# A change to a kernel

A Trainium2 kernel in raw Bass. Each change is traced through the code before it is run; then its result is given, and at the end why.

## The inputs

From the reference program:

~~~python
D_MODEL = 1024
BATCH = 1
SEQ = 128
DEPTH = 2
DEC_BATCH = 1
DEC_SEQ = 512
PAST_LEN = 128
GRID_W = 64
MIX_WIDTH = D_MODEL
CONV_CH = D_MODEL // 4
HYENA_CH = D_MODEL // 4
FOURIER_CH = D_MODEL // 4
HEAD_DIM = 64
N_Q_HEADS = (D_MODEL // 4) // HEAD_DIM
N_KV_HEADS = N_Q_HEADS // 2
Q_PER_KV = N_Q_HEADS // N_KV_HEADS
ATT_CH = N_Q_HEADS * HEAD_DIM
IN_COLS = 2 * CONV_CH + 3 * HYENA_CH + FOURIER_CH + (N_Q_HEADS + 2 * N_KV_HEADS) * HEAD_DIM
CONV_WIDTH = 31
SHORT_WIDTH = 3
HYENA_ORDER = 2
HYENA_EMB = 33
HYENA_FFN = 64
HYENA_DECAY_TARGET = 1e-2
HYENA_FAST_PCT = 0.3
HYENA_SLOW_PCT = 1.5
HYENA_SHIFT = 0.05
WINDOW = 128
ATT_BLOCK = 128
ROPE_BASE = 10000.0
N_GROUPS = 4
EXPERTS_PER_GROUP = 8
N_EXPERTS = N_GROUPS * EXPERTS_PER_GROUP
TOP_K = 2
D_EXPERT = 256
MOE_BLOCK = 256
N_MOD = 6
EPS = 1e-6
NEG_INF = -1e30
kernel_name = "hybrid_prefix_diffusion_trunk_step"
~~~

The reference program's inputs, by name, type and shape:

~~~text
x_prompt: float32 [1, 128, 1024]
x_sample: float32 [1, 512, 1024]
cache_k: float32 [1, 2, 128, 2, 64]
cache_v: float32 [1, 2, 128, 2, 64]
c: float32 [1, 1024]
c_ctx: float32 [1024]
ada_w: float32 [2, 1024, 6144]
ada_b: float32 [2, 6144]
norm1_g: float32 [2, 1024]
norm2_g: float32 [2, 1024]
w_in: float32 [2, 1024, 2048]
conv_dw_w: float32 [2, 31, 256]
conv_dw_b: float32 [2, 256]
conv_ln_g: float32 [2, 256]
conv_ln_b: float32 [2, 256]
hy_short_w: float32 [2, 3, 768]
hy_short_b: float32 [2, 768]
hy_fw1: float32 [2, 33, 64]
hy_fb1: float32 [2, 64]
hy_freq1: float32 [2, 64]
hy_fw2: float32 [2, 64, 64]
hy_fb2: float32 [2, 64]
hy_freq2: float32 [2, 64]
hy_fw3: float32 [2, 64, 1024]
hy_fb3: float32 [2, 1024]
hy_d: float32 [2, 2, 256]
attn_sink: float32 [2, 4]
w_out: float32 [2, 1024, 1024]
router_coarse_w: float32 [2, 1024, 4]
router_coarse_b: float32 [2, 4]
router_fine_w: float32 [2, 1024, 32]
router_fine_b: float32 [2, 32]
exp_gate: float32 [2, 32, 1024, 256]
exp_up: float32 [2, 32, 1024, 256]
exp_down: float32 [2, 32, 256, 1024]
norm_f_g: float32 [1024]
~~~

## The kernel

This version passes the check below. Parts that the changes do not touch are left out, as marked.

~~~python
import numpy as np
import concourse.bass as bass
from concourse import mybir
from contextlib import ExitStack
F32 = mybir.dt.float32
I32 = mybir.dt.int32
U32 = mybir.dt.uint32
ALU = mybir.AluOpType
ACT = mybir.ActivationFunctionType
AX = mybir.AxisListType
P = 128
D = 1024
KC = D // P
LS, LP = 512, 128
T = LS + LP
NT = T // P
DEPTH = 2
CH = 256
TAPS = 31
PAD = TAPS // 2
# ... lines 21 to 24 left out
NG, EPG, NE, FE = 4, 8, 32, 256
# ... lines 26 to 35 left out
NSTAT = NE - 2 * SLOTS
UNIT = 2 * D
# ... lines 38 to 40 left out
ROWS = TAPS + 3 + 9 + 3 + 2
R_DWB, R_LNG, R_LNB, R_SW, R_SB, R_HD = TAPS, TAPS + 1, TAPS + 2, TAPS + 3, TAPS + 12, TAPS + 15
def constants():
# ... lines 44 to 60 left out
    c["mix_s"] = f(tile_rows(np.concatenate([np.cos(g), np.sin(g)], axis=1) / np.sqrt(LS * CH)))
# ... lines 62 to 91 left out
def trunk(nc, io, out):
    ctx = ExitStack()
    with ctx:
# ... lines 95 to 98 left out
        def at(base, off, *dims):
            n = int(np.prod(dims))
            v = base[:, off:off + n]
            if len(dims) == 1:
                return v
            names = "abcde"[:len(dims)]
            return v.rearrange("p (" + " ".join(names) + ") -> p " + " ".join(names),
                               **{x: d for x, d in zip(names[1:], dims[1:])})
        X = sb("X", [P, NT, D])
        hT = sb("hT", [P, KC, T])
        yT = sb("yT", [P, KC, T])
        ring = sb("ring", [P, 6, UNIT])
        fwd_s = sb("fwd_s", [P, 4, LS])
        inv_s = sb("inv_s", [P, 4, LS])
        mix_s = sb("mix_s", [P, 4, LS])
# ... lines 114 to 157 left out
        hflat = hT[:, :, :].rearrange("p k t -> p (k t)")
# ... lines 159 to 178 left out
        u = ([yT[:, 2 + c, :] for c in range(2)] + [at(ring[:, 5, :], i * T, T) for i in range(3)]
# ... lines 180 to 185 left out
        kspec = at(hflat, 0, 2, NT, CH)
        yspec = at(hflat, 2560, 2, NT, CH)
# ... lines 188 to 191 left out
        fbase = [work, hflat]
# ... lines 193 to 195 left out
        h2 = [at(work, 3072, T), at(hflat, 3 * T, T)]
        ek = [at(iflat, 1024, 2, 2, CH), at(hflat, 0, 2, 2, CH)]
        evod = [at(b, 2560, NT, 2, CH) for b in (yflat, hflat)]
# ... lines 199 to 219 left out
        nfb = at(hflat, 2 * UNIT, D)
        units = [ring[:, i, :] for i in range(6)] + [v.rearrange("p q t -> p (q t)") for v in (inv_s, mix_s, fwd_s)] \
            + [hflat[:, i * UNIT:(i + 1) * UNIT] for i in range(2)]
# ... lines 223 to 226 left out
        def rt(*dims):
            o = R[0]
            R[0] += int(np.prod(dims))
            return at(work, 3072 + o, *dims)
# ... lines 231 to 237 left out
        def kept(*dims):
            o = R[0]
            R[0] += int(np.prod(dims))
            return at(route, o, *dims)
# ... lines 242 to 253 left out
        before = kept(NT + 1, NE)
# ... lines 255 to 287 left out
        ps = ctx.enter_context(nc.psum_tensor("ps", [P, 8, 512], F32))
# ... lines 289 to 302 left out
        w_full = [sem(f"w_full{b}") for b in range(4)]
        a_full = [sem(f"a_full{b}") for b in range(2)]
        a_used = sem("a_used")
# ... lines 306 to 313 left out
        st_dg = sem("st_dg")
# ... lines 315 to 317 left out
        h_act = sem("h_act")
        h_dve = sem("h_dve")
        cv_mm = sem("cv_mm")
        cv_sig = sem("cv_sig")
        cv_glu = sem("cv_glu")
        cv_tap = sem("cv_tap")
# ... lines 324 to 365 left out
        k_out = sem("k_out")
# ... lines 367 to 408 left out
        y_mm = sem("y_mm")
# ... lines 410 to 430 left out
        yc_in = [sem(f"yc_in{t}") for t in range(NT)]
        yc_half = sem("yc_half")
        yc_sum = sem("yc_sum")
        x_new = sem("x_new")
        out_st = sem("out_st")
        y_fin = sem("y_fin")
        per_layer = {s.num: n for s, n in (
# ... lines 438 to 444 stand in the diff
            (at_t, 20), (at_te, 20), (at_pv, 5), (at_o, 20), (yd_ok, 5),
            (hy_lay, 3), (hy_phase, 2), (hy_sine, 2), (hy_f, 10), (hy_raw, 10), (hy_abs, 10), (hy_eo, 10), (hy_norm, 2),
            (hy_rn, 2), (hy_k, 6), (hy_es, 4), (hy_kd, 4), (hy_ke, 2), (hy_sum, 14), (k_out, 32), (k_in, 32),
            (hy_u, 7), (hy_u1, 7), (hy_uc, 7), (hy_zt, 4), (hy_z, 4), (hy_dz, 4), (hy_fz, 10), (hy_ez, 4),
            (hy_y, 6), (hy_inv, 4), (hy_zn, 4),
            (gate_out, 64), (gate_in, 48), (wo_mm, 10), (x_mid, 20), (hs_mm, 10), (hs_ev, 10),
            (hs_st[0], 48), (hs_st[1], 32), (ro_mm, 5), (ro_lg, 5), (ro_sub, 2), (ro_exp, 2), (ro_oh, NT), (ro_rank, NT), (ro_tab, 1),
            (ro_1h, NT), (ro_tb, 3 * NT), (ro_tok, 2), (ro_w, 1), (ro_wm, 2),
            (ro_ox, 2 * NT),
            (xg_in[0], 8 * NSTAT), (xg_in[1], 8 * NSTAT), (y_out[0], 8 * NSTAT - 16), (y_out[1], 8 * NSTAT - 16),
            (xt_mm, NSTAT), (xe_ok, NSTAT), (g_mm, NSTAT), (sg_ok, NSTAT), (hm_ok, NSTAT), (ht_mm, NSTAT),
            (he_ok, NSTAT), (y_mm, NSTAT), (ye_ok, NSTAT - 1),
            *((s, 16) for s in yc_in), (yc_half, 16), (yc_sum, 5), (x_new, 5))}
        def nth(l, s, n):
            return per_layer[s.num] * l + n
        CONV_U, FOUR_U, ATT_U, HY_U, OUT_U = 0, 2, 3, 5, 8
        def wbuf(j, *dims):
            return at(ring[:, j % 4, :], 0, *dims)
        def w_count(l, j):
            return 16 * (2 + 3 * l + j // 4) + 16 * ((j % 4 == 3) * l + (j == OUT_U + 3)) + l * 32 * uses(0, j % 4, NSTAT) \
                + 16 * l * apos[32:40].count(j % 4)
# ... lines 466 to 471 left out
        def gu_sem(l, n):
            return (w_full + a_full[1:])[slot_of(l, n)]
        def dn_sem(l, n):
            return (wd_full + [a_full[0], const_in, x_in])[slot_of(l, n)]
        def gu_count(l, n):
            q = slot_of(l, n)
            earlier = w_count(l, OUT_U + q) if q < 4 else 16 * len([p for p in apos if p >= 5])
            return earlier + 32 * uses(l, q, n + 1)
        def dn_count(l, n):
# ... lines 481 to 494 stand in the diff
        def a_free(p):
            if p in (25, 41):
                return p - 1
            before_ = [n for n in range(p) if apos[n] == apos[p]]
            return before_[-1] + 1 if before_ else 0
        def norm_event(l, n, t):
            return 10 * l + 5 * n + t
        GRP = ((0, LS), (LS, T))
        def tap(m, j):
            r = R_SW + 3 * j + m // 2
            return prmT[:, m % 2, r:r + 1]
        def of_tile(t):
            return slice(t // 2 + 256 * (t % 2), 256 * (t % 2) + 256, 2) if t < 4 else slice(LS, T)
        block = ctx.enter_context(nc.Block())
        def filter_parameters(eng, l):
            for dst, src in (
# ... lines 511 to 519 left out
                eng.dma_start(dst, src).then_inc(fpar_in, 16)
        @block.sync
        def _(sp):
            def table(dst, name, done):
                full = dst[:, :] if len(dst.shape) == 2 else dst[:, :, :]
                sp.dma_start(full, io["c_" + name]).then_inc(done, 16)
            def ada_piece(p):
                l, b, k = p // 24, p % 24 // 8, p % 8
                if a_free(p):
                    sp.wait_ge(a_used, a_free(p))
                sp.dma_start(abuf(p, UNIT), io["ada_w"][l].rearrange("(p k) n -> p k n", k=KC)[:, k, UNIT * b:UNIT * (b + 1)]) \
                    .then_inc(a_sem(p), 16)
            def in_unit(l, j):
# ... lines 533 to 547 stand in the diff
                if j == 0:
                    sp.wait_ge(at_mm, nth(l, at_mm, 5))
                else:
                    sp.wait_ge(hy_u, nth(l, hy_u, 2 * j + 1))
                if j == 3:
                    w = io["w_out"][l][3 * CH:4 * CH, :].rearrange("(g r d) n -> g d r n", g=2, r=2)
                    for g in range(2):
                        sp.dma_start(wbuf(OUT_U + j, 2, D)[g * HD:(g + 1) * HD], w[g]).then_inc(w_full[j % 4], 16)
                    return
                w = io["w_out"][l].rearrange("(i p) n -> p i n", p=P)
                sp.dma_start(wbuf(OUT_U + j, 2, D), w[:, 2 * j:2 * j + 2, :]).then_inc(w_full[j % 4], 16)
            def spectra(l, o):
                sp.wait_ge(k_out, 16 * (2 * l + o + 1))
                sp.dma_start(kspec.rearrange("p q t c -> p (q t c)"), K_dram[2 * l + o]).then_inc(k_in, 16)
            def half_turns(l):
                sp.wait_ge(at_ev, nth(l, at_ev, 6))
                sp.wait_ge(cv_glu, nth(l, cv_glu, 2))
# ... lines 565 to 570 left out
            def gate_rows(l, dst):
                sp.wait_ge(gate_out, nth(l, gate_out, 32))
                src = G_dram[l, 0].rearrange("(a g) h c -> a (g h c)", a=1).to_broadcast([P, 2 * D])
                sp.dma_start(dst.rearrange("p g d -> p (g d)"), src).then_inc(gate_in, 16)
# ... lines 575 to 577 left out
            sp.dma_start(X[:, 4, :], io["x_prompt"][0]).then_inc(x_in, 16)
            for dst, name in ((win, "win"), (fwd_s, "fwd_s"), (fwd_p, "fwd_p")):
                table(dst, name, win_in)
            for p in range(8):
                ada_piece(p)
            for l in range(DEPTH):
                if l == 0:
                    in_unit(l, 0)
# ... lines 586 to 596 stand in the diff
                    for dst, name in ((rope, "rope"), (inv_p, "inv_p"), (iota_, "iota")):
                        table(dst, name, tab_in)
                    for p in range(8, 18):
                        ada_piece(p)
                    sp.wait_ge(hy_kd, 4)
                    table(inv_s, "inv_s", tab_in)
                in_unit(l, 4)
                in_unit(l, 5)
                if l == 0:
                    for p in range(18, 23):
                        ada_piece(p)
                in_unit(l, 6)
                if l == 0:
                    ada_piece(23)
                ada_piece(24 + 16 * l)
                half_turns(l)
                in_unit(l, 7)
                out_unit(l, 0)
                sp.wait_ge(fo_a, nth(l, fo_a, 4))
                ada_piece(25 + 16 * l)
# ... lines 617 to 622 left out
                ada_piece(26 + 16 * l)
                ada_piece(27 + 16 * l)
                sp.wait_ge(hy_y, nth(l, hy_y, 3))
                spectra(l, 1)
                for p in range(28, 32):
                    ada_piece(p + 16 * l)
# ... lines 629 to 636 left out
                def gate_up_next(n):
                    gate_up_in(n, l * NE + n, gu_sem(l, n) if n < NSTAT else d_wg[n % SLOTS])
                def down_next(n):
                    down_in(n, l * NE + n, dn_sem(l, n) if n < NSTAT else d_wd[n % SLOTS])
# ... lines 641 to 644 left out
                sp.wait_ge(a_used, 32 + 16 * l)
                sp.wait_ge(hy_zn, nth(l, hy_zn, 4))
                for q in range(2):
                    sp.wait_ge(w_full[q], w_count(l, OUT_U + q))
# ... lines 649 to 673 left out
                for n in range(4 + l, NSTAT + SLOTS):
                    if n == NSTAT and l > 0:
# ... lines 676 to 678 left out
                    sp.wait_ge(y_mm, nth(l, y_mm, slot_before(l, n) + 1))
                    down_next(n)
                sp.wait_ge(ro_tab, l + 1)
                turns = sp.value_load(nturn[0:1, 0:1], min_val=SLOTS, max_val=(NBLK - NSTAT) // SLOTS)
                with sp.Fori(1, turns) as j:
                    for s in range(SLOTS):
                        e = sp.value_load(ebi[0:1, bass.ds(j * SLOTS + (s + NSTAT), 1)], min_val=0, max_val=NE - 1)
                        sp.wait_ge(d_g, j * SLOTS + (s - 1))
# ... lines 687 to 692 stand in the diff
                for s in range(SLOTS):
                    sp.wait_ge(y_out[s], nth(l + 1, y_out[s], 0))
                    sp.wait_ge(d_yout[s], turns * 16 + 16)
                sp.wait_ge(d_xe, turns * SLOTS + 1)
                yrow = Y_dram.rearrange("(t p k) d -> t p (k d)", p=P, k=TOPK)
                for t in range(NT):
                    if t == 0:
                        sp.dma_start(ycomb[0][:, 0, :], yrow[0][:, 0:D]).then_inc(yc_half, 16)
# ... lines 701 to 713 stand in the diff
                    sp.wait_ge(over_done, 4 * (l + 1))
                    sp.sem_clear(over_range)
                    sp.sem_inc(over_clear)
            for t in range(NT):
                sp.wait_ge(y_fin, t + 1)
                dst = out["y_sample"][0, t * P:(t + 1) * P, :] if t < 4 else out["y_prompt"][0]
                sp.dma_start(dst, X[:, t, :]).then_inc(out_st, 16)
# ... lines 721 to 723 left out
        def _(pool):
            def parameters(l):
                for dst, src in (
                        (prm[0:TAPS, :], io["conv_dw_w"][l]),
# ... lines 728 to 738 left out
                    pool.dma_start(dst, src).then_inc(par_in, 16)
# ... lines 740 to 767 left out
            for l in range(DEPTH):
                for q, part in enumerate((2, 5)):
# ... lines 770 to 777 left out
            pool.wait_ge(h_act, NT)
            pool.wait_ge(h_dve, NT)
            for k in range(KC):
                pool.tensor_scalar(hT[:, k, LS:T], hT[:, k, LS:T], gain[:, 0, 0, k, 1:2], mods[:, 0, 0, k, 1:2],
# ... lines 782 to 784 left out
            for l in range(DEPTH):
                pool.wait_ge(k_out, 32 * (l + 1))
# ... lines 787 to 818 left out
                for n in range(NSTAT):
# ... lines 820 to 822 left out
                    if n + SLOTS == NSTAT and l > 0:
                        pool.wait_ge(over_clear, l)
                    gather_rows(s, tabs[:, 0, n + SLOTS:n + SLOTS + 1], xg_in[s] if n + SLOTS < NSTAT else d_xg[s])
                    if n + 1 < NSTAT:
# ... lines 827 to 829 left out
                    scatter_rows(s, tabs[:, 1, n:n + 1], y_out[s] if n + SLOTS < NSTAT else d_yout[s])
# ... lines 831 to 836 left out
                turns = pool.value_load(nturn[0:1, 0:1], min_val=SLOTS, max_val=(NBLK - NSTAT) // SLOTS)
                with pool.Fori(0, turns) as j:
                    for s in range(SLOTS):
# ... lines 840 to 843 left out
                        pool.tensor_copy(icol[:, s, 0:1], tabs[:, 0, bass.ds(j * SLOTS + (SLOTS + s + NSTAT), 1)])
                        pool.tensor_copy(icol[:, s, 1:2], tabs[:, 1, bass.ds(j * SLOTS + (s + NSTAT), 1)]).then_inc(d_ic, 1)
# ... lines 846 to 864 left out
        def _(pe):
            mm = nc.tensor.matmul
            tr = nc.tensor.transpose
            def ada(p):
                l, b, k = p // 24, p % 24 // 8, p % 8
                if k == 0 and p:
                    pe.wait_ge(row_ev, 3 * l + b)
                    pe.wait_ge(mods_ok, nth(l, mods_ok, (0, 3, 5)[b]))
                pe.wait_ge(a_sem(p), a_count(p))
                w = abuf(p, UNIT)
                for g in range(4):
                    last = mm(ps[32 * g:32 * g + 32, 5, :], c_act[:, k, :], w[:, 512 * g:512 * g + 512],
                              start=(k == 0), stop=(k == KC - 1))
                last.then_inc(a_used, 1)
# ... lines 879 to 943 left out
            def columns_of_x(l, n, t, banks):
                e = norm_event(l, n, t)
                pe.wait_ge(xn_ok, e + 1)
                rows = ycomb[t][:, 1, :] if l and n == 0 else xn[t % 2]
                for q in range(2):
                    for i in range(4):
                        k, dst = 4 * q + i, ps[:, banks[q], i * P:(i + 1) * P]
                        last = tr(dst, rows[:, k * P:(k + 1) * P], ident)
                    last.then_inc(n_mm, 1)
# ... lines 953 to 955 left out
            ada(0)
# ... lines 957 to 961 left out
            for t in range(2):
                columns_of_x(0, 0, t, ((0, 1), (2, 3))[t % 2])
            ada(1)
# ... lines 965 to 967 left out
            for t in range(2, NT):
                pe.wait_ge(h_act, t - 1)
                pe.wait_ge(h_dve, t - 1)
                columns_of_x(0, 0, t, ((0, 1), (2, 3))[t % 2])
                filter_rows(0, 0, t)
                ada(t)
            for p in range(5, KC):
                ada(p)
# ... lines 976 to 1015 stand in the diff
                w = wbuf(FOUR_U, KC, CH)
                pe.wait_ge(cv_glu, nth(l, cv_glu, 2))
                for t in range(NT):
                    for k in range(KC):
                        last = mm(ps[:, t, 0:CH], hT[:, k, of_tile(t)], w[:, k, :], start=(k == 0), stop=(k == KC - 1))
                    last.then_inc(fo_x, 1)
                    if t == 0:
                        ada_columns(l, 1)
                    elif l == 0:
                        ada(15 + t)
# ... lines 1026 to 1028 left out
                for c in range(2):
                    for e in range(2):
                        for t in range(2):
                            last = mm(ps[:, (6, 7, 0, 3)[2 * c + e], :], fX[:, 2 * e + t, c:CH:2], mix_s[:, 2 * e + t, :],
                                      start=(t == 0), stop=(t == 1))
                        last.then_inc(fo_a, 1)
                        if l == 0:
                            ada(20 + 2 * c + e)
                for c in range(2):
                    mm(ps[:, 1 + c, 0:CH], fX[:, 4, c:CH:2], mix_p[:, 0, :], start=True, stop=True).then_inc(fo_a, 1)
                pe.wait_ge(w_full[3], w_count(l, ATT_U))
                pe.wait_ge(w_full[0], w_count(l, ATT_U + 1))
                wa = [wbuf(ATT_U + h, 4, 512) for h in range(2)]
                pe.wait_ge(fo_ae, nth(l, fo_ae, 6))
                for m, bank, col in ((0, 0, 0), (1, 1, 0), (2, 4, P)):
                    if m == 2:
                        pe.wait_ge(at_ev, nth(l, at_ev, 2))
                    for k in range(KC):
                        lhs = wa[k // 4][:, k % 4, m * P:(m + 1) * P]
                        mm(ps[:, bank, :], lhs, hT[:, k, 0:LS], start=(k == 0), stop=(k == KC - 1))
                        last = mm(ps[:, (2, 3, 2)[m], col:col + LP], lhs, hT[:, k, LS:T], start=(k == 0), stop=(k == KC - 1))
# ... lines 1050 to 1052 left out
                for t in range(4):
                    for k in range(KC):
                        last = mm(ps[:, 6, t * P:(t + 1) * P], hT[:, k, t * P:(t + 1) * P], wa[k // 4][:, k % 4, 384:512],
                                  start=(k == 0), stop=(k == KC - 1))
                last.then_inc(at_mm, 1)
                for k in range(KC):
                    last = mm(ps[:, 7, 0:256], hT[:, k, LS:T], wa[k // 4][:, k % 4, 256:512], start=(k == 0), stop=(k == KC - 1))
# ... lines 1060 to 1069 left out
                pe.wait_ge(cv_tap, nth(l, cv_tap, 2 * TAPS))
# ... lines 1071 to 1075 left out
                for j in range(3):
                    pe.wait_ge(w_full[(HY_U + j) % 4], w_count(l, HY_U + j))
                wh = [wbuf(HY_U + j, KC, 256) for j in range(3)]
                def hyena_tile(m, k0, k1):
                    if m and k0 == 0:
                        pe.wait_ge(hy_uc, nth(l, hy_uc, m + 1))
                    for k in range(k0, k1):
                        last = mm(ps[:, 7, :], wh[m // 2][:, k, m % 2 * P:(m % 2 + 1) * P], hT[:, k, 0:LS],
# ... lines 1084 to 1086 left out
                for m in range(6):
                    for k in range(KC):
                        last = mm(ps[:, (3, 6)[m // 4], m % 4 * P:(m % 4 + 1) * P], wh[m // 2][:, k, m % 2 * P:(m % 2 + 1) * P],
                                  hT[:, k, LS:T], start=(k == 0), stop=(k == KC - 1))
# ... lines 1091 to 1121 left out
                for i in range(NT):
# ... lines 1123 to 1137 left out
                    for t in range(nk):
                        for kv in range(2):
                            if i == 4:
                                v = vtok[:, 4, kv * HD:(kv + 1) * HD]
                            elif t == 0:
# ... lines 1143 to 1151 left out
                for o in range(2):
# ... lines 1153 to 1159 left out
                    ada(24 + 16 * l + 4 * o)
# ... lines 1161 to 1173 left out
                    ada(25 + 16 * l + 4 * o)
                    for c in range(2):
# ... lines 1176 to 1186 left out
                        ada(26 + 16 * l + 4 * o + c)
                pe.wait_ge(hy_zn, nth(l, hy_zn, 4))
                pe.wait_ge(ya_ok, nth(l, ya_ok, 4))
                for j in range(4):
                    pe.wait_ge(w_full[j], w_count(l, OUT_U + j))
                wo = [wbuf(OUT_U + j, 2, D) for j in range(4)]
                def router(t):
                    e = norm_event(l, 1, t)
                    pe.wait_ge(h_act, e + 1)
                    pe.wait_ge(h_dve, e + 1)
                    for k in range(KC):
                        last = mm(ps[:, 1, 36 * t:36 * t + 36], hT[:, k, t * P:(t + 1) * P], wr[:, k, :],
# ... lines 1199 to 1211 left out
                def rows_of_h(t):
                    for q in range(2):
                        for i in range(4):
                            last = tr(ps[:, 2 + q, i * P:(i + 1) * P], hT[:, 4 * q + i, t * P:(t + 1) * P], ident)
# ... lines 1216 to 1219 left out
                for t in range(NT):
                    for h in range(2):
# ... lines 1222 to 1231 left out
                        if h == 0 and t >= 1:
                            if t >= 2:
                                pe.wait_ge(hs_ev, nth(l, hs_ev, 2 * (t - 1)))
                            elif l == 0:
                                pe.wait_ge(mods_ok, nth(1, mods_ok, 3))
                            columns_of_x(l, 1, t - 1, (2, 3))
# ... lines 1238 to 1245 left out
                columns_of_x(l, 1, NT - 1, (4, 1))
# ... lines 1247 to 1290 left out
                for n in range(NSTAT):
# ... lines 1292 to 1295 left out
                    if l + 1 < DEPTH:
                        if n == 4:
                            filter_first(l + 1)
                        elif n == 6:
                            filter_second(l + 1)
                        elif 8 <= n < 8 + NT:
                            filter_rows(l + 1, 0, n - 8)
                        elif n in (14, 15):
                            filter_spectrum(l + 1, 0, n - 14)
                        elif n == 16:
                            filter_rest(l + 1, 0)
                        elif 17 <= n < 17 + NT:
                            filter_rows(l + 1, 1, n - 17)
                        elif n in (22, 23):
                            filter_spectrum(l + 1, 1, n - 22)
                        elif n == 24:
                            filter_rest(l + 1, 1)
                        elif n == 26:
# ... lines 1314 to 1324 left out
                    if n + 1 < NSTAT:
# ... lines 1326 to 1340 left out
                    down(s, n).then_inc(y_mm, 1)
                pe.wait_ge(ro_tab, l + 1)
                turns = pe.value_load(nturn[0:1, 0:1], min_val=SLOTS, max_val=(NBLK - NSTAT) // SLOTS)
                with pe.Fori(0, turns) as j:
                    for s in range(SLOTS):
# ... lines 1346 to 1348 left out
                        gate_up(s, NSTAT + s).then_inc(d_g, 1)
# ... lines 1350 to 1356 left out
                        hidden_in(s).then_inc(d_ht, 1)
                        pe.wait_ge(d_he, i)
                        pe.wait_ge(d_wd[s], j * 16 + 16)
                        pe.wait_ge(d_ye, i)
                        down(s, NSTAT + s).then_inc(d_y, 1)
                pe.wait_ge(d_ye, turns * SLOTS + 1)
                if l + 1 < DEPTH:
# ... lines 1364 to 1377 stand in the diff
            def scaled_rows(l, n, t):
                act.wait_ge(st_dg, norm_event(l, n, t) + 1)
                rows = ycomb[t][:, 1, :] if l and n == 0 else xn[t % 2]
                A(rows, X[:, t, :], ACT.Copy, scale=stat[:, 2, n, t:t + 1]).then_inc(xn_ok, 1)
            def statistics(l, n, t, out_):
                e = norm_event(l, n, t)
                A(out_, X[:, t, :], ACT.Square, accum_out=stat[:, 0, n, t:t + 1]).then_inc(st_sq, 1)
                act.wait_ge(st_sq, e + 1)
                A(stat[:, 1, n, t:t + 1], stat[:, 0, n, t:t + 1], ACT.Sqrt, bias=epsc[:, :], scale=1.0 / D).then_inc(st_rt, 1)
            def modulate(l, n, t, bank):
                e = norm_event(l, n, t)
                g = 0 if t < 4 else 1
                act.wait_ge(n_mm, 2 * e + 1)
                for i in range(4):
                    last = A(hT[:, i, t * P:(t + 1) * P], ps[:, bank, i * P:(i + 1) * P], ACT.Identity,
                             scale=gain[:, l, n, i, g:g + 1], bias=mods[:, l, 2 * n, i, g:g + 1])
                last.then_inc(h_act, 1)
            def ada_rows(l, b):
                act.wait_ge(a_used, 24 * l + 8 * b + 8)
# ... lines 1397 to 1413 left out
            def filter_store(l, o):
                fo = 2 * l + o
                if fo:
                    act.wait_ge(k_out, 16 * fo)
# ... lines 1418 to 1421 left out
                act.dma_start(K_dram[fo], knew.rearrange("p q t c -> p (q t c)")).then_inc(k_out, 16)
            for q, name in enumerate(("c", "c_ctx")):
# ... lines 1424 to 1430 left out
            def raw_rows(t):
                act.wait_ge(n_mm, 2 * t + 1)
                A(hT[:, 0:4, t * P:(t + 1) * P], ps[:, (0, 2)[t % 2], :].rearrange("p (k t) -> p k t", k=4), ACT.Copy).then_inc(h_act, 1)
# ... lines 1434 to 1436 left out
            scaled_rows(0, 0, 0)
            scaled_rows(0, 0, 1)
# ... lines 1439 to 1442 left out
            scaled_rows(0, 0, 2)
            filter_abs(0, 0, 1)
            raw_rows(2)
            scaled_rows(0, 0, 3)
            filter_abs(0, 0, 2)
            raw_rows(3)
            scaled_rows(0, 0, 4)
# ... lines 1450 to 1455 left out
            act.wait_ge(h_act, NT)
            act.wait_ge(h_dve, NT)
            for k in range(KC):
                A(hT[:, k, 0:LS], hT[:, k, 0:LS], ACT.Identity, scale=gain[:, 0, 0, k, 0:1],
# ... lines 1460 to 1463 left out
            for l in range(DEPTH):
                for c in range(2):
# ... lines 1466 to 1468 left out
                    elif l == 0:
                        for t in range(2, NT):
                            filter_abs(0, 1, t)
                        filter_even(0, 1, 0)
                        filter_even(0, 1, 1)
                    act.wait_ge(cv_mm, nth(l, cv_mm, 2 * c + 1))
                    A(sig[:, c, 0:LS], ps[:, 2 + c, :], ACT.Sigmoid).then_inc(cv_sig, 1)
                if l == 0:
# ... lines 1477 to 1483 stand in the diff
                for t in range(NT):
                    act.wait_ge(fo_x, nth(l, fo_x, t + 1))
                    A(fX[:, t, :], ps[:, t, 0:CH], ACT.Copy).then_inc(fo_xe, 1)
                act.wait_ge(k_out, 32 * (l + 1))
                for c in range(2):
                    for e in range(2):
                        act.wait_ge(fo_a, nth(l, fo_a, 2 * c + e + 1))
# ... lines 1491 to 1582 left out
                for t in range(NT):
                    act.wait_ge(x_mid, nth(l, x_mid, 4 * t + 4))
                    if t >= 2:
                        act.wait_ge(n_mm, 2 * norm_event(l, 1, t - 2) + 2)
                    statistics(l, 1, t, xn[t % 2])
                    scaled_rows(l, 1, t)
# ... lines 1589 to 1592 left out
                    modulate(l, 1, t, 2 if t < NT - 1 else 4)
# ... lines 1594 to 1608 left out
                for n in range(NSTAT):
# ... lines 1610 to 1612 left out
                    if n + 1 < NSTAT:
# ... lines 1614 to 1620 left out
                    if l + 1 < DEPTH:
                        if n == 5:
                            filter_sine(l + 1, 0)
                        elif n == 7:
                            filter_sine(l + 1, 1)
                        elif 8 <= n < 8 + NT:
                            filter_abs(l + 1, 0, n - 8)
                        elif n in (14, 15):
                            filter_even(l + 1, 0, n - 14)
                        elif n == 16:
                            filter_store(l + 1, 0)
                        elif 17 <= n < 17 + NT:
                            filter_abs(l + 1, 1, n - 17)
                        elif n in (22, 23):
                            filter_even(l + 1, 1, n - 22)
                        elif n == 24:
                            filter_store(l + 1, 1)
                act.wait_ge(ro_tab, l + 1)
                turns = act.value_load(nturn[0:1, 0:1], min_val=SLOTS, max_val=(NBLK - NSTAT) // SLOTS)
                with act.Fori(0, turns) as j:
                    for s in range(SLOTS):
                        act.wait_ge(d_g, j * SLOTS + (s + 1))
                        A(sg[BR:P, s, :], ps[0:BR, 1, 0:FE], ACT.Silu).then_inc(d_sg, 1)
                        act.wait_ge(d_xt, j * SLOTS + (s + 2))
                        rows_out(1 - s).then_inc(d_xe, 1)
# ... lines 1646 to 1659 stand in the diff
            chain = [0]
            def step(ins):
                chain[0] += 1
                ins.then_inc(dchain, 1)
                dve.wait_ge(dchain, chain[0])
            def bc(ap, n):
                return ap.rearrange("p (a b) -> p a b", b=1).to_broadcast([P, ap.shape[1], n])
            def row(ap, n):
                return ap.rearrange("p (b a) -> p b a", b=1).to_broadcast([P, n, ap.shape[1]])
            def root(l, n, t):
                e = norm_event(l, n, t)
                dve.wait_ge(st_rt, e + 1)
                return V.reciprocal(stat[:, 2, n, t:t + 1], stat[:, 1, n, t:t + 1])
            def modulate(l, n, t, bank):
                e = norm_event(l, n, t)
                g = 0 if t < 4 else 1
                dve.wait_ge(n_mm, 2 * e + 2)
                for i in range(4):
                    last = V.tensor_scalar(hT[:, 4 + i, t * P:(t + 1) * P], ps[:, bank, i * P:(i + 1) * P],
                                           gain[:, l, n, 4 + i, g:g + 1], mods[:, l, 2 * n, 4 + i, g:g + 1], ALU.mult, ALU.add)
                last.then_inc(h_dve, 1)
# ... lines 1681 to 1686 left out
            def gate_row(l, b):
                r0 = 0 if b == 1 else 64
                dve.wait_ge(a_used, 24 * l + 8 * b + 8)
# ... lines 1690 to 1737 left out
            def filter_sums(l, o, f):
                fo = 2 * l + o
                if fo and f == 0:
                    dve.wait_ge(k_out, 16 * fo)
# ... lines 1742 to 1755 left out
            def raw_rows(t):
                dve.wait_ge(n_mm, 2 * t + 2)
                V.tensor_copy(hT[:, 4:8, t * P:(t + 1) * P], ps[:, (1, 3)[t % 2], :].rearrange("p (k t) -> p k t", k=4)) \
                    .then_inc(h_dve, 1)
            dve.wait_ge(const_in, 32)
            filter_sine(0, 0)
            for t in range(NT):
                root(0, 0, t).then_inc(st_dg, 1)
# ... lines 1764 to 1780 left out
            for l in range(DEPTH):
# ... lines 1782 to 1792 left out
                for c in range(2):
                    dve.wait_ge(cv_sig, nth(l, cv_sig, c + 1))
                    dve.wait_ge(cv_mm, nth(l, cv_mm, 2 * c + 2))
                    V.tensor_tensor(glu[:, c, PAD:PAD + LS], ps[:, c, :], sig[:, c, 0:LS], ALU.mult)
                dve.wait_ge(cv_sig, nth(l, cv_sig, 3))
                for c in range(2):
                    V.tensor_tensor(glu[:, c, 2 * PAD + LS:2 * PAD + T], ps[:, 4, c * P:(c + 1) * P], sig[:, c, LS:T],
                                    ALU.mult).then_inc(cv_glu, 1)
                if l == 0:
                    small_parameters(0)
                dve.wait_ge(cv_glu, nth(l, cv_glu, 2))
                dve.wait_ge(par_ev, 3 * (l + 1))
                for j in range(TAPS):
                    if j == 3 or j == 18 and l == 0:
                        conditioning(l, 1 if j == 3 else 2)
                    for c in range(2):
                        if j == 0:
                            V.tensor_scalar(acc[:, c, :], glu[:, c, j:j + CONV], prmT[:, c, j:j + 1],
                                            prmT[:, c, R_DWB:R_DWB + 1], ALU.mult, ALU.add).then_inc(cv_tap, 1)
                        else:
                            dve.wait_ge(cv_tap, nth(l, cv_tap, 2 * j + c - 1))
                            V.scalar_tensor_tensor(out=acc[:, c, :], in0=glu[:, c, j:j + CONV], scalar=prmT[:, c, j:j + 1],
                                                   in1=acc[:, c, :], op0=ALU.mult, op1=ALU.add).then_inc(cv_tap, 1)
                dve.wait_ge(tab_in, 112 + 96 * l)
                dve.wait_ge(at_rot, nth(l, at_rot, 64))
                dve.wait_ge(cv_tap, nth(l, cv_tap, 2 * TAPS))
# ... lines 1819 to 1824 left out
                def outer_tap(m, which, src, dst):
                    n = src.shape[-1]
                    a, b = (1, 0) if which == 0 else (0, 1)
                    return V.scalar_tensor_tensor(out=dst[:, a:n - b], in0=src[:, b:n - a], scalar=tap(m, which),
                                                  in1=dst[:, a:n - b], op0=ALU.mult, op1=ALU.add)
# ... lines 1830 to 1958 left out
                def place(t):
# ... lines 1960 to 1973 left out
                for t in range(NT):
# ... lines 1975 to 1982 left out
                    if t:
                        modulate(l, 1, t - 1, 3)
                    if t >= 2:
                        place(t - 2)
                    residual(t, 1)
                    if t < NT - 1:
                        root(l, 1, t).then_inc(st_dg, 1)
                choose_group(NT - 2)
                root(l, 1, NT - 1).then_inc(st_dg, 1)
                modulate(l, 1, NT - 1, 1)
                choose_experts(NT - 2)
                place(NT - 2)
# ... lines 1995 to 2000 left out
                place(NT - 1)
# ... lines 2002 to 2018 left out
                def overflow_experts():
# ... lines 2020 to 2032 left out
                    step(V.tensor_scalar(nturn[:, 1:2], cum[:, NE - 1:NE], float(NE - NSTAT + 1), None, ALU.add))
# ... lines 2034 to 2079 left out
                for n in range(NSTAT):
# ... lines 2081 to 2092 left out
                    if n + 1 == NSTAT and l > 0:
                        dve.wait_ge(over_clear, l)
                    dve.wait_ge(y_mm, nth(l, y_mm, n + 1))
                    if n >= SLOTS:
                        dve.wait_ge(y_out[s], nth(l, y_out[s], 16 * (n // SLOTS)))
                    V.tensor_tensor(ye[:, s, :], ps[:, 3, :], geff[:, s, :], ALU.mult) \
                        .then_inc(ye_ok if n + 1 < NSTAT else d_ye, 1)
                    if l + 1 < DEPTH:
                        if n == 4:
                            filter_sine(l + 1, 0)
                        elif n == 6:
                            filter_sine(l + 1, 1)
                        elif 8 <= n < 8 + NT:
# ... lines 2106 to 2108 left out
                        elif n in (14, 15):
                            filter_sums(l + 1, 0, n - 14)
                        elif n == 16:
                            filter_norm(l + 1, 0)
                        elif 17 <= n < 17 + NT:
                            filter_window(l + 1, 1, n - 17)
                        elif n in (22, 23):
                            filter_sums(l + 1, 1, n - 22)
                        elif n == 24:
                            filter_norm(l + 1, 1)
                        elif n == 26:
# ... lines 2120 to 2122 left out
                    elif n == 5:
                        overflow_blocks()
                    elif 11 <= n < 11 + 2 * NT:
                        overflow_entries(n - 11)
                    elif n == 23:
                        overflow_tables()
                dve.wait_ge(ro_tab, l + 1)
                turns = dve.value_load(nturn[0:1, 0:1], min_val=SLOTS, max_val=(NBLK - NSTAT) // SLOTS)
                with dve.Fori(0, turns) as j:
                    for s in range(SLOTS):
                        i = j * SLOTS + (s + 1)
                        V.tensor_copy(wcol[:, s, :], wsl[:, :, bass.ds(j * SLOTS + (s + NSTAT), 1)]).then_inc(d_gf, 1)
# ... lines 2135 to 2147 left out
                        dve.wait_ge(d_yout[s], j * 16 + 16)
                        dve.sem_inc(nop)
                        dve.wait_ge(d_gf, j * (3 * SLOTS) + (3 * s + 3))
                        V.tensor_tensor(ye[:, s, :], ps[:, 3, :], geff[:, s, :], ALU.mult).then_inc(d_ye, 1)
                if l + 1 < DEPTH:
                    dve.sem_inc(over_done)
                for t in range(NT + 2):
                    if t < NT:
# ... lines 2156 to 2167 stand in the diff
                        V.scalar_tensor_tensor(out=X[:, i, :], in0=X[:, i, :], scalar=stat[:, 2, 0, i:i + 1], in1=nfb,
                                               op0=ALU.mult, op1=ALU.mult).then_inc(y_fin, 1)
                    if l + 1 == DEPTH and 1 <= t <= NT:
                        step(root(DEPTH, 0, t - 1))
                    if t < NT:
                        if t == 0:
# ... lines 2174 to 2179 stand in the diff
          "exp_down norm_f_g").split()
OUTPUTS = {"y_prompt": (1, LP, D), "y_sample": (1, LS, D), "state_k": (1, DEPTH, LP, 2, HD),
           "state_v": (1, DEPTH, LP, 2, HD)}
def program(nc, arrays):
    io = {}
    for name, a in arrays.items():
        io[name] = nc.dram_tensor("in_" + name, a.shape, mybir.dt.from_np(a.dtype), kind="ExternalInput").ap()
# ... lines 2187 to 2197 left out
~~~

## The check

Each version is built for the chip and then run in the instruction-level simulator with its race detector on. The run must end, and the outputs must be finite and agree with the reference within bounds. A version can fail by a data race, a semaphore race, a deadlock, NaN or inf, wrong values, a read of memory that it has not written, or a refusal by the build. The simulator fills memory that was never written with NaN and refuses most reads of bytes that still belong to an earlier tile.

## Change 1, to the kernel above

~~~diff
--- before.py
+++ after.py
@@ -438,7 +438,7 @@
             (a_used, 24), (row_ev, 3), (ada_t, 3), (mods_ok, 8), (par_ev, 3),
             (fpar_in, 128), (par_in, 224),
             (st_sq, 10), (st_rt, 10), (st_dg, 10), (n_mm, 20), (h_act, 10), (h_dve, 10),
-            (cv_mm, 4), (cv_sig, 3), (cv_glu, 2), (cv_tap, 2 * TAPS),
+            (cv_mm, 5), (cv_sig, 3), (cv_glu, 2), (cv_tap, 2 * TAPS),
             (ln_mm, 1), (ln_ctr, 2), (ln_sq, 2), (ln_var, 1), (ln_rt, 2), (ln_out, 2), (ya_ok, 4),
             (fo_x, 5), (fo_xe, 5), (fo_a, 6), (fo_ae, 6), (fo_ac, 4), (fo_be, 2), (fo_b, 2), (yc_ok, 2),
             (at_mm, 5), (at_ev, 8), (at_rot, 64), (at_rope, 3), (kv_out, 32), (at_s, 20), (at_max, 5), (at_exp, 20),
@@ -481,14 +481,14 @@
             q = slot_of(l, n)
             earlier = (0, 0, 16 * len([p for p in apos[:32 + 16 * l] if p == 4]), 32, 64)[q] + 16 * l * uses(0, q, NSTAT)
             return earlier + 16 * uses(l, q, n + 1)
-        apos = [(4, 5, 0, 1, 2, 3)[p] if p < 6 else (4, 6)[p % 2] if 24 <= p < 32 or p >= 40 else 2 + p % 2 if p in (34, 35)
-                else 4 + p % 2 for p in range(24 * DEPTH)]
+        apos = [(4, 5, 0, 1, 2, 3)[p] if p < 6 else (4, 6)[p % 2] if 24 <= p < 32 or p >= 40
+                else (3, 9, 4, 5, 3, 4, 5, 3)[p - 32] if p >= 32 else 4 + p % 2 for p in range(24 * DEPTH)]
         def abuf(p, *dims):
-            return at(ring[:, apos[p], :] if apos[p] < 6 else mix_s.rearrange("p q t -> p (q t)"), 0, *dims)
+            return at(ring[:, apos[p], :] if apos[p] < 6 else hflat if apos[p] == 9 else mix_s.rearrange("p q t -> p (q t)"), 0, *dims)
         def a_sem(p):
             return w_full[apos[p]] if apos[p] < 4 else a_full[min(apos[p], 5) - 4]
         def a_count(p):
-            if p >= 32 and apos[p] < 4:
+            if p >= 32 and apos[p] == 3:
                 return w_count(1, apos[p]) - 16 - 16 * apos[p:40].count(apos[p]) + 16
             return 16 * (len([n for n in range(p) if min(apos[n], 5) == min(apos[p], 5)]) + 1) \
                 + 16 * (p >= 32 and apos[p] == 4) * uses(0, 2, NSTAT)
@@ -533,15 +533,15 @@
                 lo, n, k0, k1 = {0: (0, 512, 0, 4), 1: (0, 512, 4, 8), 2: (1280, 256, 0, 8), 3: (1536, 512, 0, 4),
                                  4: (1536, 512, 4, 8), 5: (512, 256, 0, 8), 6: (768, 256, 0, 8), 7: (1024, 256, 0, 8)}[j]
                 if j in (4, 5):
-                    sp.wait_ge(cv_mm, nth(l, cv_mm, 4))
+                    sp.wait_ge(cv_mm, nth(l, cv_mm, 5))
                 elif j == 6:
                     sp.wait_ge(fo_x, nth(l, fo_x, 5))
                 elif j == 7:
                     sp.wait_ge(at_mm, nth(l, at_mm, 5))
                 elif l == 0:
                     sp.wait_ge(a_used, 3 + j)
-                elif j in (2, 3):
-                    sp.wait_ge(a_used, 33 + j)
+                elif j == 3:
+                    sp.wait_ge(a_used, 40)
                 w = io["w_in"][l].rearrange("(k p) n -> p k n", p=P)
                 sp.dma_start(wbuf(j, k1 - k0, n), w[:, k0:k1, lo:lo + n]).then_inc(w_full[j % 4], 16)
             def out_unit(l, j):
@@ -586,11 +586,10 @@
                     in_unit(l, 1)
                     for dst, name in ((mix_p, "mix_p"), (mix_c, "mix_c"), (mix_s, "mix_s")):
                         table(dst, name, tab_in)
-                in_unit(l, 2)
+                if l == 0:
+                    in_unit(l, 2)
                 in_unit(l, 3)
                 if l > 0:
-                    ada_piece(38)
-                    ada_piece(39)
                     table(mix_s, "mix_s", tab_in)
                     table(inv_s, "inv_s", tab_in)
                 if l == 0:
@@ -687,6 +686,13 @@
                         gate_up_in(NSTAT + s, l * NE + e, d_wg[s])
                         sp.wait_ge(d_y, j * SLOTS + (s - 1))
                         down_in(NSTAT + s, l * NE + e, d_wd[s])
+                if l + 1 < DEPTH:
+                    sp.wait_ge(y_mm, nth(l, y_mm, NSTAT))
+                    in_unit(l + 1, 0)
+                    in_unit(l + 1, 1)
+                    ada_piece(32)
+                    sp.wait_ge(k_out, 16 * 2 * DEPTH)
+                    ada_piece(33)
                 if l + 1 == DEPTH:
                     sp.dma_start(nfb, io["norm_f_g"].rearrange("(a d) -> a d", a=1).to_broadcast([P, D])).then_inc(tab_in, 16)
                 sp.wait_ge(k_out, 16 * 2 * DEPTH)
@@ -701,13 +707,12 @@
                         sp.dma_start(ycomb[0][:, 1, :], yrow[0][:, D:2 * D]).then_inc(yc_in[0], 16)
                         continue
                     sp.dma_start(ycomb[t].rearrange("p k d -> p (k d)"), yrow[t]).then_inc(yc_in[t], 16)
-                    if l + 1 < DEPTH and t:
-                        ada_piece(31 + t)
+                    if l + 1 < DEPTH and t < NT - 1:
+                        ada_piece(33 + t)
                 if l + 1 < DEPTH:
-                    in_unit(l + 1, 0)
-                    in_unit(l + 1, 1)
-                    ada_piece(36)
-                    ada_piece(37)
+                    in_unit(l + 1, 2)
+                    for p in range(37, 40):
+                        ada_piece(p)
                     for dst, name in ((rope, "rope"), (mix_c, "mix_c"), (mix_p, "mix_p"), (inv_p, "inv_p")):
                         table(dst, name, tab_in)
                 if l + 1 < DEPTH:
@@ -976,40 +981,61 @@
             filter_spectrum(0, 0, 0)
             ada_columns(0, 0)
             for l in range(DEPTH):
+                wc = [wbuf(CONV_U + h, 4, 512) for h in range(2)]
+                def conv_tile(t):
+                    for n, m in enumerate((2, 0, 3, 1)):
+                        for k in range(KC):
+                            dst = ps[:, m, t * P:(t + 1) * P] if t < NT - 1 else ps[:, 4, m * P:(m + 1) * P]
+                            last = mm(dst, wc[k // 4][:, k % 4, m * P:(m + 1) * P], hT[:, k, t * P:(t + 1) * P],
+                                      start=(k == 0), stop=(k == KC - 1))
+                        if t == NT - 2 or t == NT - 1 and n == 3:
+                            last.then_inc(cv_mm, 1)
+                def tile_modulated(t):
+                    pe.wait_ge(h_act, norm_event(l, 0, t + 1))
+                    pe.wait_ge(h_dve, norm_event(l, 0, t + 1))
                 if l:
-                    pe.wait_ge(h_act, norm_event(l, 0, NT))
-                    pe.wait_ge(h_dve, norm_event(l, 0, NT))
+                    ada(32)
+                    ada(33)
+                    columns_of_x(l, 0, 0, (6, 7))
+                    ada(34)
+                    pe.wait_ge(w_full[0], w_count(l, CONV_U))
+                    pe.wait_ge(w_full[1], w_count(l, CONV_U + 1))
+                    for t in range(1, NT):
+                        tile_modulated(t - 1)
+                        columns_of_x(l, 0, t, (6, 7))
+                        conv_tile(t - 1)
+                        ada(34 + t)
+                    tile_modulated(NT - 1)
+                    conv_tile(NT - 1)
+                    ada(39)
                 else:
                     pe.wait_ge(mods_ok, 3)
-                pe.wait_ge(w_full[0], w_count(l, CONV_U))
-                pe.wait_ge(w_full[1], w_count(l, CONV_U + 1))
-                wc = [wbuf(CONV_U + h, 4, 512) for h in range(2)]
-                for c in range(2):
+                    pe.wait_ge(w_full[0], w_count(l, CONV_U))
+                    pe.wait_ge(w_full[1], w_count(l, CONV_U + 1))
+                for c in range(2 if l == 0 else 0):
                     for m in (2 + c, c):
                         for k in range(KC):
-                            if l == 0 and m == 2:
+                            if m == 2:
                                 pe.wait_ge(hm_act, k + 1)
                                 pe.wait_ge(set_up, 3 + k)
                             lhs = wc[k // 4][:, k % 4, m * P:(m + 1) * P]
                             mm(ps[:, m, :], lhs, hT[:, k, 0:LS], start=(k == 0), stop=(k == KC - 1))
                             last = mm(ps[:, 4, m * P:(m + 1) * P], lhs, hT[:, k, LS:T], start=(k == 0), stop=(k == KC - 1))
                             if k == KC - 1:
-                                last.then_inc(cv_mm, 1)
+                                last.then_inc(cv_mm, 1 + (m == 1))
                             place = 4 * (2 * c + (m < 2)) + k // 2
-                            if l == 0 and k % 2 and place == 0:
+                            if k % 2 and place == 0:
                                 filter_spectrum(0, 0, 1)
-                            elif l == 0 and k % 2 and place == 2:
+                            elif k % 2 and place == 2:
                                 filter_rest(0, 0)
-                            elif l == 0 and k % 2 and 0 <= place - 4 < NT:
+                            elif k % 2 and 0 <= place - 4 < NT:
                                 filter_rows(0, 1, place - 4)
-                            elif l == 0 and k % 2 and place in (10, 12):
+                            elif k % 2 and place in (10, 12):
                                 filter_spectrum(0, 1, place // 2 - 5)
-                            elif l == 0 and k % 2 and place == 14:
+                            elif k % 2 and place == 14:
                                 filter_rest(0, 1)
-                            if l == 0 and k % 4 == 3:
+                            if k % 4 == 3:
                                 ada(8 + place // 2)
-                            elif l and k == KC - 1 and place in (3, 7):
-                                ada(38 + place // 4)
                 if l == 0:
                     small_parameters(0)
                 pe.wait_ge(w_full[2], w_count(l, FOUR_U))
@@ -1364,14 +1390,6 @@
                     pe.sem_inc(over_done)
                     pe.wait_ge(hy_ke, 2 * (l + 2))
                     pe.wait_ge(par_ev, 3 * (l + 2))
-                    for t in range(NT):
-                        e = norm_event(l + 1, 0, t)
-                        if t >= 2:
-                            pe.wait_ge(h_act, e - 1)
-                            pe.wait_ge(h_dve, e - 1)
-                        columns_of_x(l + 1, 0, t, ((0, 1), (2, 3))[t % 2])
-                        for p in ((), (32,), (33, 34), (35,), (36, 37))[t]:
-                            ada(p)
         @block.scalar
         def _(act):
             A = nc.scalar.activation
@@ -1477,7 +1495,7 @@
                     filter_store(0, 1)
                 else:
                     ada_rows(1, 1)
-                act.wait_ge(cv_mm, nth(l, cv_mm, 4))
+                act.wait_ge(cv_mm, nth(l, cv_mm, 5))
                 A(sig[:, :, LS:T], ps[:, 4, 2 * P:4 * P].rearrange("p (c t) -> p c t", c=2), ACT.Sigmoid).then_inc(cv_sig, 1)
                 if l == 0:
                     ada_rows(0, 1)
@@ -1646,14 +1664,14 @@
                 if l + 1 < DEPTH:
                     act.sem_inc(over_done)
                 A(stat[:, 1, 0, 0:1], epsc[:, :], ACT.Sqrt)
-                for t in range(NT + 2):
-                    if l + 1 < DEPTH and 1 <= t <= NT:
-                        scaled_rows(l + 1, 0, t - 1)
-                    if l + 1 < DEPTH and t >= 2:
-                        modulate(l + 1, 0, t - 2, (0, 2)[t % 2])
+                for t in range(NT + 1):
                     if t < NT:
                         act.wait_ge(x_new, nth(l, x_new, t + 1))
                         statistics(l + 1, 0, t, ycomb[t][:, 1, :])
+                    if l + 1 < DEPTH and t:
+                        modulate(l + 1, 0, t - 1, 6)
+                    if l + 1 < DEPTH and t < NT:
+                        scaled_rows(l + 1, 0, t)
         @block.vector
         def _(dve):
             V = nc.vector
@@ -2156,12 +2174,7 @@
                         first = yc_in[t] if t else yc_half
                         dve.wait_ge(first, nth(l, first, 16))
                         V.tensor_tensor(X[:, t, :], X[:, t, :], ycomb[t][:, 0, :], ALU.add).then_inc(yc_sum, 1)
-                    if l + 1 < DEPTH:
-                        if 1 <= t <= NT:
-                            root(l + 1, 0, t - 1).then_inc(st_dg, 1)
-                        if t >= 2:
-                            modulate(l + 1, 0, t - 2, (1, 3)[t % 2])
-                    elif t >= 2:
+                    if l + 1 == DEPTH and t >= 2:
                         i = t - 2
                         if i == 0:
                             dve.wait_ge(tab_in, 224)
@@ -2174,6 +2187,10 @@
                             dve.wait_ge(yc_in[t], nth(l, yc_in[t], 16))
                         dve.wait_ge(yc_sum, nth(l, yc_sum, t + 1))
                         V.tensor_tensor(X[:, t, :], X[:, t, :], ycomb[t][:, 1, :], ALU.add).then_inc(x_new, 1)
+                    if l + 1 < DEPTH and 1 <= t <= NT:
+                        modulate(l + 1, 0, t - 1, 7)
+                    if l + 1 < DEPTH and t < NT:
+                        root(l + 1, 0, t).then_inc(st_dg, 1)
 INPUTS = ("x_prompt x_sample cache_k cache_v c c_ctx ada_w ada_b norm1_g norm2_g w_in conv_dw_w conv_dw_b "
           "conv_ln_g conv_ln_b hy_short_w hy_short_b hy_fw1 hy_fb1 hy_freq1 hy_fw2 hy_fb2 hy_freq2 hy_fw3 hy_fb3 "
           "hy_d attn_sink w_out router_coarse_w router_coarse_b router_fine_w router_fine_b exp_gate exp_up "
~~~

### Trace

1. The hunks, in order:
- `cv_mm` goes from 4 to 5 per layer.
- `apos` for pieces 32..39 becomes (3,9,4,5,3,4,5,3). Position 9 is `hflat` words 0..2047.
- `a_sem` is untouched. `a_count` now takes its ring branch for position 3 only.
- `in_unit` j=4,5 waits for `cv_mm` 5. In layer 1, j=3 waits for `a_used` 40 and j=2 has no wait.
- `in_unit(1,2)` moves, and pieces 38 and 39 leave their old place.
- After SP's overflow loop come a `y_mm` wait, units 0 and 1, piece 32, a `k_out` wait and piece 33.
- The `yrow` loop issues `ada_piece(33 + t)`. Unit 2 and pieces 37..39 follow it.
- PE gets a per-tile convolution (banks 0..4) interleaved with transposes in banks 6 and 7. Its old norm loop goes.
- ACT and DVE reorder statistics, root, modulation and scaling.

2. `cv_mm`. In layer 1, `conv_tile(3)` visits m=2,0,3,1 and increments once each, reaching 4. `conv_tile(4)` increments at n=3, reaching 5. Sigmoid c=0 needs 1 (bank 2) and DVE needs 2 (bank 0); c=1 needs 3 (bank 3) and 4 (bank 1). Bank 4 is read after 5. Layer 0 adds 1+1+1+2=5, the 2 standing on m=1, the last tile. The new total agrees on both paths.

3. Are the accumulation groups safe? Each tile writes 128 columns with `start` at k=0, and its eight matmuls are consecutive, so no other group in that bank is open when `start` clears bits. Finished columns are not added to again. The Trainium skill's PSUM page says the clear touches bits and not data, so earlier tiles survive.

4. Could the norm pipeline deadlock? At t=0 ACT does statistics, DVE does the root and ACT scales. PE runs ada(32), ada(33), then `columns_of_x(l,0,0,(6,7))`. At t=1 ACT does statistics, modulates tile 0 and then scales tile 1. DVE adds X, modulates tile 0 and produces root 1. PE waits for tile 0 modulated before refilling banks 6 and 7 for tile 1. The middle trip t=3 has the same shape. At t=5 both engines modulate tile 4 and PE convolves it. No cycle appears.

5. SP against PE. In the `yrow` loop t=0 continues, then t=1,2,3 issue pieces 34, 35, 36 and t=4 issues none. Piece 36 (position 3) has predecessor 32, so it waits for `a_used` 33. PE reaches ada(32) without needing later rows. Piece 37 follows 34 and waits for 35; 38 follows 35 and waits for 36; 39 follows 36 and waits for 37. PE at those points needs from SP only units 0 and 1, the earlier pieces and `yc_in` loads, all already issued. No deadlock follows.

6. `w_full[3]` counts. Position 3 occurs at 32, 36 and 39, and `w_count` adds 48. For p=32 `a_count` subtracts 16+48 and adds 16, for 36 it subtracts 16+32 and adds 16, and for 39 it subtracts 16+16 and adds 16. These are three successive targets below unit 3. Piece 36 waits for ada(32), 39 waits for ada(36), and unit 3 waits for all 40, so one load at a time is in flight on this semaphore.

7. Position 9 in memory. Piece 33 writes `hflat[:,0:2048]` after `k_out` 64, which covers the layer 1 filter stores. PE consumes it in ada(33), before the tile 0 transposes whose `n_mm` permits modulation into `hT`. PE order therefore protects the next writers. The exact users of this space in the expert slots are partly left out.

8. Position 9 in semaphores. `a_full[min(apos[p], 5) - 4]` maps positions 5, 6 and 9 all to `a_full[1]`. Pieces 33, 35 and 38 therefore share it. For 33, `a_count` is 16*(earlier such pieces + 1), call it N; for 35 it is N+16.

9. Is piece 33's load complete before 35 may increment? `a_free(33)` finds no earlier position 9 and returns 0. `a_free(35)` searches for `apos[n] == apos[p]`, that is 5, and skips 33 (position 9). Pieces 24..31 are 4 or 6, so the last hit is 23 and the wait is `a_used` 24, long satisfied (SP waited for 32 already in layer 0).

10. What stands between the two on SP? Waits on `k_out`, `y_out[s]`, `d_yout[s]` and `d_xe`, then row loads for t=0 and t=1, piece 34 (its `a_free` is 31, position 4's last being 30), and the t=2 row load. None waits for `a_full[1]` or for `a_used` 34. The first new `a_used` wait is piece 36's, after 35. The `y_out`, `d_yout` and `d_xe` waits concern expert traffic and say nothing of piece 33's landing.

11. PE's ada(33) waits `a_full[1] >= N`. The increments from 33 and those from 35 can both be pending, so some of 35's sixteen can raise the count to N while some of 33's data has not landed. The Trainium skill's DMA page describes this: two DMAs in flight on one semaphore let the later's engine completions fill the earlier's count, and issue on one queue gives no completion order. Does the old code have this overlap? There 37 shared position 5 with 33 and waited for `a_used` 34, so it did not. Nor do 25 and 41, which carry the special return `p - 1`, so an earlier user of the semaphore is consumed first. The new pair has no such order.

12. Early reuse of ring 0, 1 and 3. `in_unit(1,0)` and piece 32 now precede the `d_yout` and `d_xe` waits, behind `y_mm` NSTAT and the overflow loop's own waits. If overflow blocks NSTAT and NSTAT+1 use those units, PE's last turn could still read them. `slot_of` and the unit mapping are left out, so this remains possible and unproved.

13. Ranking. The shared `a_full[1]` between pieces 33 and 35 follows wholly from printed lines and exists on every build. It is a wait that different increments can meet. The overflow reuse rests on unseen lines and ranks second. The forecast is a semaphore race at PE's wait for piece 33.

Verdict before the run: it fails with a semaphore race (chance of passing: 12 in 100).

### Result

The version failed with a semaphore race.

~~~text
SemaphoreRace: SP (I-423) increments semaphore 113:a_full1 from 240 to 256 and is not ordered after PE (I-4054)'s wait for it >= 240, which can be met by SP (I-401) (incremented it to 240) and also by this update: on hardware the wait may pass after either.
~~~

## Trying a fix

Step 11 found it: `a_full1` is `a_full[1]`, 240 is piece 33's count, and 256 is reached by piece 35, I-423. `a_free` must compare by semaphore, as `a_count` does, so that piece 35 waits for `a_used` 34, when `ada(33)` has passed its wait.

~~~diff
--- before.py
+++ after.py
@@ -496,5 +496,5 @@
             if p in (25, 41):
                 return p - 1
-            before_ = [n for n in range(p) if apos[n] == apos[p]]
+            before_ = [n for n in range(p) if min(apos[n], 5) == min(apos[p], 5)]
             return before_[-1] + 1 if before_ else 0
         def norm_event(l, n, t):
~~~

Piece 35 now waits for `a_used` 34, which orders its increments after PE's wait for 240. Piece 33 gains only a wait for 32, already met; other pieces keep their values. No deadlock should follow, since `ada(32)` and `ada(33)` need no later row load. Left as risks are units 0, 1, 3 and `hflat` against the overflow blocks, whose mapping is left out, and any fault the early stop hid. Chance of passing: 80 in 100.

The patched version passed the check.

The run confirms that ordering piece 35 after `ada(33)` closes the race; the patched version was not run on a chip. This cures the fault and gives up the overlap of loads 33 and 35, with SP's row loads for t=3 and 4 held behind that wait. "`a_free` must compare by semaphore" is too strong: any wait for `ada(33)`, or for the full count of piece 33's load, before piece 35 would do. The unit mapping risk stays unsettled.

## Why change 1 failed

A wait for at least a count of DMA increments is safe against another DMA's increment that it did not count only if that increment is ordered after the wait, or after the increments that the wait counted. Piece 35 had neither order, as the run's message and the Trainium skill's DMA page together show. Before the change, the next load after piece 33 on this semaphore was piece 37, and their equal positions made the buffer guard serve as the semaphore guard. On a chip `ada(33)` could read `hflat` before piece 33 has landed; this was not run on one.

The trace in hindsight. The forecast was right. Steps 9 and 11 decided it, and they hold: the guard compared positions while `a_sem` merged them. Step 12 rests on left-out lines (`slot_of`) and claims only a possibility. The patched version leaves that early reuse as it was; its pass shows no fault in the simulated run and settles nothing about a chip. Step 7 also leaves expert users of `hflat` unseen.

To carry over. When a buffer is moved to a new place but keeps a shared DMA semaphore, check that the next load on that semaphore waits until the earlier load's waiter has passed, or until the earlier load's full count has arrived; a guard computed per buffer does not by itself supply either order.
